# A change to a kernel

A Trainium2 kernel in raw Bass. Each change is traced through the code before it is run; then its result is given, and at the end why.

## The inputs

From the reference program:

~~~python
D_MODEL = 1024
BATCH = 1
SEQ = 256
DEPTH = 1
GRID_W = 64
CTX_LEN = 256
HEAD_DIM = 64
A_HEADS = 4
A_KV_HEADS = 2
A_WIDTH = A_HEADS * HEAD_DIM
A_KV_WIDTH = A_KV_HEADS * HEAD_DIM
HY_WIDTH = 256
HY_ORDER = 2
HY_IN = (HY_ORDER + 1) * HY_WIDTH
HY_BANDS = 16
HY_EMB_DIM = 1 + 2 * HY_BANDS
HY_HIDDEN = 64
HY_FILTER_CH = 2 * HY_ORDER * HY_WIDTH
HY_FAST_DECAY = 0.3
HY_SLOW_DECAY = 1.5
HY_TARGET = 1e-2
D_HEADS = 4
D_VALUE_DIM = 2 * HEAD_DIM
D_WIDTH = D_HEADS * D_VALUE_DIM
D_QK_WIDTH = D_HEADS * 2 * HEAD_DIM
MIX_WIDTH = A_WIDTH + HY_WIDTH + D_WIDTH
IN_SPLITS = (A_WIDTH, A_WIDTH + A_KV_WIDTH, A_WIDTH + 2 * A_KV_WIDTH, A_WIDTH + 2 * A_KV_WIDTH + HY_IN, A_WIDTH + 2 * A_KV_WIDTH + HY_IN + D_QK_WIDTH, A_WIDTH + 2 * A_KV_WIDTH + HY_IN + 2 * D_QK_WIDTH)
IN_WIDTH = A_WIDTH + 2 * A_KV_WIDTH + HY_IN + 2 * D_QK_WIDTH + D_WIDTH
D_FF = 2816
ROPE_THETA = 10000.0
Q_BLOCK = 128
EPS = 1e-6
DEPTH_2 = 2
HEAD_DIM_2 = D_MODEL // 16
SB_HEADS = 6
def setup_inputs(seed=0):
    out = dict(first_inputs(seed))
    for name, value in second_inputs(seed + 1).items():
        if name != "x":
            out[name + "_2"] = value
    return out
def setup_inputs(seed=0):
    import zlib
    import numpy as np
    out = dict(_drawn_inputs(seed))
    spreads = {}
    factors = {'norm1_g': 7.772,
     'norm2_g': 6.061,
     'qn_a': 8.0,
     'kn_a': 8.0,
     'qn_d': 8.0,
     'kn_d': 8.0,
     'lam_q1': 7.451,
     'lam_k1': 8.0,
     'lam_q2': 7.361,
     'lam_k2': 8.0,
     'hy_conv_b': 4.648,
     'hy_fb3': 5.408,
     'hy_freq': 8.0,
     'g_out': 6.52,
     'ffn_conv_b': 8.0,
     'sb_qn_g_2': 8.0,
     'sb_kn_g_2': 8.0,
     'ml_conv_b_2': 4.542,
     'ml_i_b_2': 64.0,
     'sg_vn_g_2': 64.0,
     'sg_b_2': 64.0,
     'out_g_2': 14.049,
     'norm2_g_2': 28.017}
    for name, (base, spread) in spreads.items():
        noise = np.random.default_rng([zlib.crc32(name.encode()), seed]).standard_normal(out[name].shape)
        drawn = base * np.exp(spread * noise) if base else spread * noise
        out[name] = jnp.asarray(drawn.astype(out[name].dtype))
    for name, factor in factors.items():
        out[name] = (out[name] * factor).astype(out[name].dtype)
    return out
~~~

## The kernel

This version passes the check below. Parts that the changes do not touch are left out, as marked.

~~~python
import math
from contextlib import ExitStack
import numpy as np
import concourse.bass as bass
from concourse import mybir
ALU = mybir.AluOpType
ACT = mybir.ActivationFunctionType
F32 = mybir.dt.float32
U32 = mybir.dt.uint32
AX = mybir.AxisListType
P = 128
D = 1024
KC = D // P
T = 256
TB = T // P
HD = 64
# ... lines 17 to 19 left out
X_COLS = A_COLS + 128 + 512
# ... lines 21 to 23 left out
IN_TILES = [(0, 384), (384, 384), (768, 512), (1280, 512), (1792, 256)]
# ... lines 25 to 29 left out
LAYERS = 2
# ... lines 31 to 33 left out
Z_COLS = 2444
# ... lines 35 to 41 left out
WSLOTS = 3
WSIZE = 4096
# ... lines 44 to 56 left out
MAIN = WSLOTS * WSIZE + 4096
# ... lines 58 to 63 left out
def gated_before(m):
    slots = PAIRS_U - 2 - FIRST_GATED
    return min(GBATCHES, max(0, -(-(m - FIRST_GATED) * GBATCHES // slots)))
# ... lines 67 to 79 stand in the diff
C1 = {}
_at = 0
for _name, _n in [("bmod", 48), ("n1g", 8), ("n2g", 8), ("hcw", 18), ("hcb", 6), ("gout", 8),
# ... lines 83 to 88 left out
for _name, _n in [("n1g", 8), ("n2g", 8), ("mcw", 24), ("mcb", 6), ("outg", 8), ("qg", 1), ("kg", 1),
# ... lines 90 to 93 left out
class Jobs:
    def __init__(self, full, free):
        self.full, self.free = full, free
        self.placed = [{} for _ in range(LAYERS + 1)]
# ... lines 98 to 104 left out
    def wait_full(self, eng, name):
        bank, n = self.where[name]
        eng.wait_ge(self.full[bank], n + 1)
    def wait_read(self, eng, name):
        bank, n = self.where[name]
        eng.wait_ge(self.free[bank], n + 1)
class Steps:
    def __init__(self, eng, sem):
        self.eng, self.sem, self.n = eng, sem, 0
    def __call__(self, ins):
        self.wait(self.later(ins))
    def later(self, ins):
        self.n += 1
        ins.then_inc(self.sem, 1)
# ... lines 119 to 121 left out
def build(nc, ins, out):
    ctx = ExitStack()
    with ctx:
# ... lines 125 to 131 left out
        jobs = Jobs(psum_full, psum_free)
        XT = sb("XT", [P, KC, T])
        HT = sb("HT", [P, KC, T])
        arena = sb("arena", [P, ARENA])
        WR = arena[:, 0:WSLOTS * WSIZE].rearrange("p (n c) -> p n c", n=WSLOTS)
        SQF = arena[:, WSLOTS * WSIZE:MAIN]
# ... lines 138 to 151 left out
        rstd = sb("rstd", [P, 2, T])
# ... lines 153 to 207 left out
        AC = view(cc_at + 4096, 2, 512)
# ... lines 209 to 211 left out
        CP2 = take(C2_COLS)
        wa_at = a_at[0]
        Z = take(TB, Z_COLS)
# ... lines 215 to 240 left out
        GR = [SQF[:, n * D:(n + 1) * D] for n in range(4)] + [take(D) for _ in range(RING - 4)]
# ... lines 242 to 246 left out
        RC = small[:, 80:82]
# ... lines 248 to 250 left out
        S1 = {n: sem(n) for n in (
            "consts_in", "x_in", "ctx_in", "silu_exp", "y_done", "filters_in", "windows_in", "rows_in", "params_in", "gain_in",
            "silu_c_ready", "x_squared", "ctx_squared", "sq_rooted", "normed", "h_ready", "sine_in",
            "sine_out", "filter_abs", "filter_norm", "lam_dots", "lam_exps", "heads_squared", "heads_mean",
# ... lines 255 to 262 stand in the diff
            "onehot", "g_stored", "w_first", "acts_in", "v_used", "row_acts", "yp_ready",
            "yp_used", "x_done", "rows_used")
        S2 = {n: sem(n) for n in LAYER_NAMES}
# ... lines 266 to 268 left out
        def s(name):
            return S1[name] if name in S1 else S2[name]
        def since(name):
            return now[0] * COUNTS.get(name, 0)
# ... lines 273 to 275 left out
        def begin_layer(layer):
            now[0] = layer
            jobs.stage(layer + 1)
        ctx.enter_context(nc.allow_non_contiguous_dma("layouts"))
        block = ctx.enter_context(nc.Block())
        loads, first_tile = [], []
# ... lines 282 to 289 left out
        def mod_rows(t):
            return SQF[:, 3072 + (t % 2) * 512:3584 + (t % 2) * 512] if t >= MODS_BEFORE_ATTENTION else \
# ... lines 292 to 306 left out
        def _(pe):
# ... lines 308 to 322 left out
            def weights(src, width):
                n = len(loads)
                if callable(src):
                    src = src(now[0])
                tile = {"src": src, "width": width, "n": n, "last": None}
# ... lines 328 to 334 left out
            def square_sums(name, slot, ready=None):
                ps = begin(name)
                for k in range(KC):
                    if ready and k % 2 == 0:
                        pe.wait_ge(ready[0], ready[1] + k // 2 + 1)
                    last = mm(ps[:, 0:T], ONES, SQ[:, slot, k, :], k == 0, k == KC - 1)
                end(last, name)
# ... lines 342 to 362 left out
            def token_job(name, w, lhs, b, c0, width, ready=None, banks=range(8)):
                ps = begin(name, banks)
                for k in range(KC):
                    if ready:
                        pe.wait_ge(ready[0], ready[1] + k + 1)
                    last = mm(ps[:, 0:width], lhs[:, k, b * P:(b + 1) * P], w[:, k, c0:c0 + width],
                              k == 0, k == KC - 1)
                end(last, name)
            def transposes(name, parts, rows=P, banks=range(8)):
                ps = begin(name, banks)
                for j, part in enumerate(parts):
                    last = pe.transpose(ps[0:rows, j * P:(j + 1) * P], part, IDENT)
                end(last, name)
# ... lines 376 to 455 left out
            for t in range(2):
                c0 = X_COLS + 384 * t
# ... lines 458 to 499 left out
            def values(i):
                kind, b, h = ITEMS[i]
                jobs.wait_read(pe, f"pt{i}")
                c, width = ((h // 2) * HD, HD) if kind == "A" else (128 + h * P, P)
# ... lines 504 to 585 left out
            def up(f):
                tile, w = weights(ins["w_up"][f], WSIZE)
                w = w.rearrange("p (k n) -> p k n", k=KC)
                channel_job(f"fa{f}", w, HT, [0, P], range(4), (s("h_ready"), KC + 1) if f == 0 else None)
                used_up.append(tile)
                channel_job(f"fv{f}", w, HT, [2 * P, 3 * P], range(4))
            def down(f):
                tile, w = weights(ins["w_down"][f], 2 * D)
# ... lines 594 to 610 left out
            down(FC // 2 - 1)
            jobs.wait_full(pe, "down3")
            for layer in range(LAYERS):
# ... lines 614 to 620 stand in the diff
                    w = w.rearrange("p (k n) -> p k n", k=KC)
                    for b in range(TB):
# ... lines 623 to 631 stand in the diff
                    for j in range(3):
# ... lines 633 to 638 stand in the diff
                mm(ps[:, 0:MLH], LE, LF[:, 0, :], True, True)
                mm(ps[:, MLH:2 * MLH], ONES, LF[:, 0, :], True, False)
                end(mm(ps[:, MLH:2 * MLH], LE, LF[:, 1, :], False, True), "bc")
                token_tile(0)
# ... lines 643 to 647 left out
                token_tile(1)
# ... lines 649 to 669 left out
                def sb_exponents(h):
                    pe.wait_ge(s("sb_spm"), since("sb_spm") + h + 1)
# ... lines 672 to 676 left out
                def sb_values(h):
                    pe.wait_ge(s("sb_w"), since("sb_w") + h + 1)
# ... lines 679 to 692 left out
                def scores_between():
                    pe.wait_ge(s("sbk_ready"), since("sbk_ready") + 1)
# ... lines 695 to 738 left out
                for g in range(4):
# ... lines 740 to 743 left out
                    open_job(f"lo{g}", g, out_tiles[g // 2][1], HT, [g % 2 * 256, g % 2 * 256 + P], range(4, KC))
                for g in (0, 1):
                    jobs.wait_read(pe, f"y2t{g}")
                for g in range(4):
                    if g % 2 == 1:
                        used_up.append(out_tiles[g // 2][0])
                    close_job(f"lo{g}", out_tiles[g // 2][1], HT, [g % 2 * 256, g % 2 * 256 + P], range(4))
                square_sums("ls2", 0, (s("l_squared"), since("l_squared") + 4))
                pe.wait_ge(s("keys_in"), since("keys_in") + 16)
                def sub_scores(t, b):
# ... lines 754 to 757 left out
                        last = mm(ps[:, j * NK:(j + 1) * NK], QP[:, 4 * t + j, b * P:(b + 1) * P],
                                  KEYS[:, (4 * t + j) * NK:(4 * t + j + 1) * NK], True, True)
# ... lines 760 to 767 stand in the diff
                        if j == 1:
                            used_up.append(tile)
                        channel_job(f"pq{2 * t + j}", w, XG, [j * 256, j * 256 + P],
                                    ready=(s("x_weighted"), since("x_weighted")) if t == 0 and j == 0 else None)
                        if t:
# ... lines 773 to 779 stand in the diff
                    for a in range(2):
                        if a == 1:
                            used_up.append(tile)
                        ps = begin(f"u{2 * q + a}", LOWER)
                        for x in range(2):
                            c = (2 * a + x) * P
                            for k in range(KC):
                                last = mm(ps[:, x * TD:(x + 1) * TD], w[:, k, c:c + P], HT[:, k, 0:TD],
# ... lines 788 to 806 left out
                def expert_values(q):
                    tile, w = weights(lambda layer: ins["peer_v_2"].rearrange("l e d -> (l e) d")[
# ... lines 809 to 818 left out
                    tile["last"] = (s("v_used"), since("v_used") + q + 1)
# ... lines 820 to 849 left out
        def _(act):
# ... lines 851 to 856 left out
            def copy_out(name, dst, src):
                jobs.wait_full(act, name)
                act.activation(dst, src, ACT.Copy).then_inc(psum_free[jobs.where[name][0]], 1)
            def bank(name):
                return psum[jobs.where[name][0]]
            def free(name):
                return psum_free[jobs.where[name][0]]
            act.wait_ge(s("params_in"), 32)
            act.activation(CE[:, :, :], CS[:, :, :], ACT.Exp, scale=-1.0).then_inc(s("silu_exp"), 1)
            def modulation_row(t):
# ... lines 867 to 869 left out
                act.activation(mod_rows(t), bank(f"modr{t}")[:, :], ACT.Copy).then_inc(free(f"modr{t}"), 1)
# ... lines 871 to 884 left out
            act.activation(SQ[:, 0, :, :], XT[:, :, :], ACT.Square).then_inc(s("x_squared"), 1)
            modulation_row(3)
            act.wait_ge(s("consts_in"), 16)
            root("sq_rooted", rstd[:, 0, :], lambda: jobs.wait_read(act, "ssx"))
# ... lines 889 to 891 left out
            root("sq_rooted", rstd[:, 1, :], lambda: jobs.wait_read(act, "ssc"))
# ... lines 893 to 932 left out
            for g in range(3):
                jobs.wait_full(act, f"ut{g}")
                act.activation(U[:, :, g * 256:(g + 1) * 256],
                               bank(f"ut{g}")[:, :].rearrange("p (b c) -> p b c", b=TB),
                               ACT.Copy).then_inc(free(f"ut{g}"), 1)
# ... lines 938 to 967 left out
            def scaled_out(name, dst, g, col):
                jobs.wait_full(act, name)
                for j in range(2):
                    last = act.activation(dst[:, 2 * g + j, :], bank(name)[:, j * T:(j + 1) * T], ACT.Copy,
                                          scale=col(2 * g + j))
                last.then_inc(free(name), 1)
            for g in (0, 1):
                scaled_out(f"yt{g}", HT, g, lambda c: CP[:, C1["gout"] + c:C1["gout"] + c + 1])
# ... lines 976 to 979 left out
            for g in (2, 3):
                scaled_out(f"yt{g}", HT, g, lambda c: CP[:, C1["gout"] + c:C1["gout"] + c + 1])
            for g in range(4):
                jobs.wait_read(act, f"wo{g}")
                act.activation(SQ[:, 0, 2 * g:2 * g + 2, :], XT[:, 2 * g:2 * g + 2, :], ACT.Square
                               ).then_inc(s("x_squared"), 1)
            root("sq_rooted", rstd[:, 0, :], lambda: jobs.wait_read(act, "ss2"))
            shifted(2, HT, 24)
# ... lines 988 to 992 left out
            for layer in range(LAYERS):
                for g in range(4):
                    jobs.wait_read(act, f"y{g}" if layer else f"down{g}")
                begin_layer(layer)
                def squares(g):
                    act.activation(SQ[:, 0, 2 * g:2 * g + 2, :], XT[:, 2 * g:2 * g + 2, :], ACT.Square
                                   ).then_inc(s("l_squared"), 1)
# ... lines 1000 to 1009 stand in the diff
                steps(act.activation(GA[:, 6:8, 0:MLH], GA[:, 6:8, 0:MLH], ACT.Exp, scale=-1.0))
                act.activation(GA[:, 6:8, 0:MLH], GA[:, 6:8, 0:MLH], ACT.Ln, bias=1.0).then_inc(s("gate_ln"), 1)
                jobs.wait_read(act, "z41")
                act.activation(Z[:, :, MLO0:MLO0 + 384], Z[:, :, MLO0:MLO0 + 384], ACT.Exp,
                               scale=-1.0).then_inc(s("o_exp"), 1)
                act.wait_ge(s("ml_conv"), since("ml_conv") + 1)
                act.activation(SQF[:, 0:1536], MQ.rearrange("p c t -> p (c t)"), ACT.Exp,
                               scale=-1.0).then_inc(s("ml_exp"), 1)
# ... lines 1018 to 1020 left out
                steps(act.activation(Z[:, :, SG0:SG0 + 512], Z[:, :, SG0:SG0 + 512], ACT.Gelu_apprx_tanh))
                act.activation(SQF[:, 3072:3584].rearrange("p (b c) -> p b c", b=TB),
                               Z[:, :, SG0 + 256:SG0 + 512], ACT.Square).then_inc(s("sg_squared"), 1)
# ... lines 1024 to 1027 left out
                act.activation(SQF[:, 1536:3072].rearrange("p (b c) -> p b c", b=TB), Z[:, :, 0:768],
                               ACT.Square).then_inc(s("sbk_squared"), 1)
                root("sbk_rooted", small[:, 0:32], lambda: act.wait_ge(s("sbk_mean"), since("sbk_mean") + 1))
                act.wait_ge(s("ml_d"), since("ml_d") + 1)
                act.activation(ML_W[:, :, :], ML_W[:, :, :], ACT.Exp, scale=-1.0).then_inc(s("ml_w"), 1)
                jobs.wait_read(act, "mt")
# ... lines 1034 to 1040 stand in the diff
                    for j in range(2):
                        c = C2["qg"] if 2 * g + j < 3 else C2["kg"]
                        last = act.activation(QK2[:, 2 * g + j, :], bank(name)[:, j * T:(j + 1) * T], ACT.Copy,
                                              scale=CP2[:, c:c + 1])
                    last.then_inc(free(name), 1)
                z_out(3, [1])
                for h in range(SBH):
                    jobs.wait_full(act, f"sz{h}")
                    last = steps.later(act.activation(SB_W[:, h, :], bank(f"sz{h}")[:, 0:384], ACT.Abs))
                    if h % 3 == 2:
                        steps.wait(last)
                        done = steps.later(act.activation(SB_W[:, h - 2:h + 1, :], SB_W[:, h - 2:h + 1, :],
                                                          ACT.Exp, scale=-1.0))
                steps.wait(done)
                for h in range(0, SBH, 2):
                    act.activation(SB_W[:, h:h + 2, :], SB_W[:, h:h + 2, :], ACT.Ln, bias=1.0
                                   ).then_inc(s("sb_exp"), 1)
                y2_squares = SQF[:, 0:2048].rearrange("p (b c) -> p b c", b=TB)
                act.wait_ge(s("y2_done"), since("y2_done") + 1)
# ... lines 1060 to 1062 left out
                for h in range(SBH):
                    jobs.wait_read(act, f"se{h}")
                    act.activation(SB_W[:, h, :], SB_W[:, h, :], ACT.Exp).then_inc(s("sb_wexp"), 1)
# ... lines 1066 to 1068 left out
                for h in range(SBH):
                    copy_out(f"so{h}", Y2[:, :, h * HD:(h + 1) * HD],
# ... lines 1071 to 1074 left out
                for g in (2, 3):
                    scaled_out(f"y2t{g}", HT, g, lambda c: CP2[:, C2["outg"] + c:C2["outg"] + c + 1])
                act.wait_ge(s("y2_mean"), since("y2_mean") + 2)
                act.activation(y2_stats[:, :, 0:SBH], y2_stats[:, :, 0:SBH], ACT.Sqrt).then_inc(s("y2_rooted"), 1)
                for g in (0, 1):
                    scaled_out(f"y2t{g}", HT, g, lambda c: CP2[:, C2["outg"] + c:C2["outg"] + c + 1])
                act.dma_start(KEYS, ins["peer_keys_2"][bass.ds(layer * P, P), :]).then_inc(s("keys_in"), 16)
# ... lines 1082 to 1084 left out
                root("l_rooted", rstd[:, 0, :], lambda: jobs.wait_read(act, "ls2"))
                def sub_scores(t, b):
                    name = f"sc{b}{t}"
                    jobs.wait_full(act, name)
                    act.activation(SC[:, b, t * 512:(t + 1) * 512], bank(name)[:, :], ACT.Copy,
                                   scale=RC[:, b:b + 1]).then_inc(free(name), 1)
                for t in range(4):
                    for j in range(2):
                        m = 2 * t + j
# ... lines 1094 to 1100 stand in the diff
                sub_scores(3, 0)
                def row_activations(g):
                    act.wait_ge(s("row_summed"), since("row_summed") + POOL_ROWS)
# ... lines 1104 to 1116 left out
                def gate_onehots(n):
                    act.wait_ge(s("onehot_raw"), since("onehot_raw") + n + 1)
                    for x in range(BATCH):
                        at = n * BATCH + x
                        rows = OH[:, 2 * (n % 2), x, :]
                        last = act.activation(rows, rows, ACT.Copy, scale=SELT[:, 2, at:at + 1])
                    last.then_inc(s("onehot"), 1)
                def gates_out(n):
                    jobs.wait_full(act, f"g{n}")
                    i = 2 * pairs_before(n)
                    act.activation(
                        WA[:, i:XTILES, n * BATCH:(n + 1) * BATCH].rearrange("p i t -> p t i"),
                        bank(f"g{n}")[:, :].rearrange("p (x i) -> p x i", x=BATCH)[:, :, i:XTILES], ACT.Copy
# ... lines 1130 to 1137 left out
                for m in range(PAIRS_U):
# ... lines 1139 to 1144 left out
                    if m == SELECT_AFTER + 1:
# ... lines 1146 to 1150 left out
                        act.wait_ge(s("gate_moved"), layer * 32 + 16)
# ... lines 1152 to 1162 left out
        def _(dve):
            begin_block()
            steps = Steps(dve, steps_dve)
            def bank(name):
                return psum[jobs.where[name][0]]
            def free(name):
                return psum_free[jobs.where[name][0]]
            def reading(name):
                jobs.wait_full(dve, name)
                return bank(name)
            def col(name, n=0):
                return CP[:, C1[name] + n:C1[name] + n + 1]
            def col2(name, n=0):
                return CP2[:, C2[name] + n:C2[name] + n + 1]
            def mean_square(name, slot):
                ps = reading(name)
                dve.tensor_scalar(rstd[:, slot, :], ps[:, 0:T], 1.0 / D, EPS, ALU.mult, ALU.add
                                  ).then_inc(free(name), 1)
# ... lines 1181 to 1272 left out
            def context_out(t):
                c0, width = IN_TILES[t]
# ... lines 1275 to 1390 left out
            for i in range(len(ITEMS) + 1):
# ... lines 1392 to 1406 left out
                if i == 10:
# ... lines 1408 to 1411 left out
                    dve.sem_inc(s("y_done"), 1)
# ... lines 1413 to 1423 left out
            dve.sem_inc(s("y_done"), 1)
# ... lines 1425 to 1435 left out
            for g in range(4):
                ps = reading(f"wo{g}")
                for j in range(2):
                    m = 2 * g + j
                    last = dve.scalar_tensor_tensor(XT[:, m, :], ps[:, j * T:(j + 1) * T], MOD[:, 16 + m, 0:1],
                                                    XT[:, m, :], ALU.mult, ALU.add)
# ... lines 1442 to 1444 left out
            mean_square("ss2", 0)
            normed_stream(2, HT, XT, 0, 2)
            def conv_gate(f):
                ps = reading(f"fa{f}")
                if f >= 2:
                    dve.wait_ge(s("gelu_a"), f - 1)
                for j in range(2):
                    c = 2 * f + j
                    a, src = AC[:, f % 2, j * T:(j + 1) * T], ps[:, j * T:(j + 1) * T]
                    steps(dve.tensor_scalar(a, src, col("fcw", FC + c), col("fcb", c), ALU.mult, ALU.add))
                    steps(dve.scalar_tensor_tensor(a[:, 1:T], src[:, 0:T - 1], col("fcw", c), a[:, 1:T],
                                                   ALU.mult, ALU.add))
                    last = dve.scalar_tensor_tensor(a[:, 0:T - 1], src[:, 1:T], col("fcw", 2 * FC + c),
# ... lines 1458 to 1462 left out
                dve.sem_inc(s("conv_a"), 1)
            def gate(f):
                ps = reading(f"fv{f}")
                dve.wait_ge(s("gelu_a"), f + 1)
                dve.tensor_tensor(GT[:, f % 2, :], ps[:, :], AG[:, f % 2, :], ALU.mult
# ... lines 1468 to 1473 stand in the diff
                gate(f - 1)
            gate(FC // 2 - 1)
            for n in range(4):
                ps = reading(f"down{n}")
                for j in range(2):
                    m = 2 * n + j
                    last = dve.scalar_tensor_tensor(XT[:, m, :], ps[:, j * T:(j + 1) * T], MOD[:, 40 + m, 0:1],
# ... lines 1481 to 1501 stand in the diff
                                  bc(CP2[:, C2["ifb"]:C2["ifb"] + 12].unsqueeze(1), P, TB, 12), ALU.add
# ... lines 1503 to 1520 stand in the diff
                                         ALU.min, ALU.subtract).then_inc(s("gate_lf"), 1)
                dve.wait_ge(s("o_exp"), since("o_exp") + 1)
                o = Z[:, :, MLO0:MLO0 + 384]
                steps(dve.tensor_scalar(o, o, 1.0, None, ALU.add))
                steps(dve.reciprocal(o, o))
                dve.wait_ge(s("ml_exp"), since("ml_exp") + 1)
                e = SQF[:, 0:1536]
                steps(dve.tensor_scalar(e, e, 1.0, None, ALU.add))
                steps(dve.reciprocal(e, e))
# ... lines 1530 to 1533 left out
                ps = reading("bc")
# ... lines 1535 to 1539 left out
                steps(dve.tensor_reduce(small[:, 24:32], heads(SQF[:, 3072:3584], 8), AX.X, ALU.add))
                ps = reading("at")
# ... lines 1542 to 1545 left out
                ps = reading("mt")
                dve.tensor_tensor(GA[:, 10:12, 0:MLH], ps[:, 0:12].rearrange("p (b h) -> p b h", b=TB), BC,
                                  ALU.add).then_inc(free("mt"), 1)
                dve.wait_ge(s("sbk_squared"), since("sbk_squared") + 1)
                steps(dve.tensor_reduce(small[:, 0:24], heads(SQF[:, 1536:3072], 24), AX.X, ALU.add))
                dve.tensor_scalar(small[:, 0:32], small[:, 0:32], 1.0 / HD, EPS, ALU.mult, ALU.add
                                  ).then_inc(s("sbk_mean"), 1)
# ... lines 1553 to 1562 left out
                dve.sem_inc(s("ml_d"), 1)
                dve.wait_ge(s("sbk_rooted"), since("sbk_rooted") + 1)
# ... lines 1565 to 1568 left out
                dve.tensor_tensor(zqk, zqk, bc(st.unsqueeze(3), P, TB, 12, HD), ALU.mult
                                  ).then_inc(s("sbk_ready"), 1)
# ... lines 1571 to 1623 left out
                dve.sem_inc(s("y2_done"), 1)
                for h in range(SBH + 1):
                    if h < SBH:
                        dve.wait_ge(s("sb_exp"), since("sb_exp") + h // 2 + 1)
# ... lines 1628 to 1630 left out
                    if h >= 1:
                        jobs.wait_read(dve, f"sz{h - 1}")
                        diagonal(SB_W[:, h - 1, :], LT).then_inc(s("sb_spm"), 1)
# ... lines 1634 to 1638 left out
                for h in range(SBH + 1):
                    if h < SBH:
                        name = f"se{h}"
                        ps = reading(name)
                        dve.tensor_scalar(SB_W[:, h, :], ps[:, 0:384], 0.0, None, ALU.min).then_inc(free(name), 1)
                    if h >= 1:
                        dve.wait_ge(s("sb_wexp"), since("sb_wexp") + h)
                        diagonal(SB_W[:, h - 1, :], LT).then_inc(s("sb_w"), 1)
                def normalise(part):
                    steps(dve.reciprocal(st[:, :, part], st[:, :, part]))
# ... lines 1649 to 1659 left out
                for g in range(4):
                    ps = reading(f"lo{g}")
                    x = XT[:, 2 * g:2 * g + 2, :]
                    dve.tensor_tensor(x, ps[:, :].rearrange("p (a t) -> p a t", a=2), x, ALU.add
                                      ).then_inc(free(f"lo{g}"), 1)
                    jobs.wait_read(dve, f"lo{g}")
# ... lines 1666 to 1685 stand in the diff
                    for r in range(2):
                        for what in ("max", "index", "replace")[:3 - r]:
# ... lines 1688 to 1742 left out
                def row_dots(first, count):
                    for n in range(first, first + count):
                        g, j = n // TOPK, n % RING
                        if n % TOPK == 0 or n == POOL_ROWS:
                            dve.wait_ge(s("rows_moved"), layer * (16 + RGROUPS * 16) + 16 + max(g + 1, 2) * 16)
                        dve.wait_ge(gathered[j], layer * slot_uses(j) + (n // RING + 1) * 16)
# ... lines 1749 to 1778 left out
                def row_sums(first, count):
                    for n in range(first, first + count):
# ... lines 1781 to 1785 left out
                        dve.wait_ge(gathered[j], layer * slot_uses(j) + (m // RING + 1) * 16)
# ... lines 1787 to 1791 left out
                        if n % TOPK == TOPK - 1:
                            dve.sem_inc(s("yp_ready"), 1)
# ... lines 1794 to 1814 left out
                for m in range(FIRST_GATED, PAIRS_U):
                    if gated_before(m):
                        gate_second(m)
                    for n in range(gated_before(m), gated_before(m + 1)):
# ... lines 1819 to 1821 left out
                        if n == GBATCHES - 1:
                            for last in range(GBATCHES - 4, GBATCHES):
                                jobs.wait_read(dve, f"g{last}")
                            dve.sem_inc(s("w_first"), 1)
# ... lines 1826 to 1829 left out
                dve.wait_ge(s("gate_moved"), layer * 32 + 32)
# ... lines 1831 to 1835 left out
                for g in range(4):
                    ps = reading(f"y{g}")
# ... lines 1838 to 1845 stand in the diff
            begin_block()
            def slot_uses(j):
                return len(range(j, 2 * ROWS, RING)) * 16
            for layer in range(LAYERS):
                begin_layer(layer)
                def move_out(n, src, name):
                    pool.dma_start(bounce[n], src[P - ROW_TOKENS:P, NSEL:2 * NSEL]).then_inc(s(name), 16)
                def move_in(n, dst, name):
                    pool.wait_ge(s(name), layer * 32 + 16)
                    pool.sem_inc(tick, 1)
# ... lines 1856 to 1861 left out
                def gathers(table, first, count):
                    rows = ins[table].rearrange("l e d -> (l e) d")
# ... lines 1864 to 1880 left out
                pool.wait_ge(s("rows_moved"), layer * (16 + RGROUPS * 16) + 16)
                pool.sem_inc(tick, 1)
# ... lines 1883 to 1888 left out
                pool.wait_ge(s("idx_moved"), layer * 32 + 32)
                pool.sem_inc(tick, 1)
                def row_product(n):
                    j = n % RING
                    pool.wait_ge(gathered[j], layer * slot_uses(j) + (n // RING + 1) * 16)
                    pool.sem_inc(tick, 1)
                    pool.tensor_tensor(GR[j], GR[j], XNG[:, 0, :], ALU.mult).then_inc(s("row_product"), 1)
                gathers("peer_u_2", 0, RING)
                pool.wait_ge(s("rows_moved"), layer * (16 + RGROUPS * 16) + 48)
                pool.sem_inc(tick, 1)
# ... lines 1899 to 1911 left out
        def _(sp):
            begin_block()
            def load(dst, src, name):
                sp.dma_start(dst, src).then_inc(s(name), 16)
            def stream(tile, before, src):
# ... lines 1917 to 1919 left out
                dst = WR[:, n % WSLOTS, 0:tile["width"]]
                if len(src.shape) == 3:
                    dst = dst.rearrange("p (a d) -> p a d", a=src.shape[1])
                sp.dma_start(dst, src).then_inc(weights_in[n % WSLOTS], 16)
            load(CS[:, :, :], ins["c"], "params_in")
            load(CP[:, :], ins["cols_1"], "params_in")
            for n, tile in enumerate(loads):
                stream(tile, loads[n - WSLOTS], tile["src"])
                if n == 0:
                    load(FW1[0:33, :], ins["hy_fw1"], "filters_in")
                    load(FW2[0:64, :], ins["hy_fw2"], "filters_in")
                if n == 1:
                    load(XT[:, :, :], ins["x"], "x_in")
                    load(KON[:, :], ins["consts"], "consts_in")
                if n == 2:
                    load(CT[:, :, :], ins["ctx"], "ctx_in")
                if n == 4:
                    load(RP[:, :], ins["rows_1"], "rows_in")
                    load(FW3[0:65, :], ins["hy_fw3"], "windows_in")
                    load(DECAY[:, :, :], ins["decay"], "windows_in")
                    load(DFT[:, :, :, :], ins["dft"], "windows_in")
# ... lines 1941 to 1953 stand in the diff
                        for g in range(4):
                            jobs.wait_full(sp, f"y{g}" if layer else f"down{g}")
                        load(WS.rearrange("p g t -> p (g t)"), ins["sg_w_2"][layer * P:(layer + 1) * P, :],
                             "layer_params_in")
            jobs.stage(LAYERS)
# ... lines 1959 to 1962 left out
def _tiles(w, width):
    k, n = w.shape
    return np.ascontiguousarray(w.reshape(k // P, P, n // width, width).transpose(2, 1, 0, 3)).reshape(
        n // width, P, (k // P) * width)
# ... lines 1967 to 2005 left out
def kernel(**inputs):
# ... lines 2007 to 2029 left out
    cols_2 = [cat([_columns(a["norm1_g_2"][l]), _columns(a["norm2_g_2"][l]), _columns(a["ml_conv_w_2"][l]),
# ... lines 2031 to 2058 left out
    ins = {k: nc.dram_tensor(f"in_{k}", v.shape, mybir.dt.from_np(v.dtype), kind="ExternalInput").ap()
# ... lines 2060 to 2064 left out
~~~

## The check

Each version is built for the chip and then run in the instruction-level simulator with its race detector on. The run must end, and the outputs must be finite and agree with the reference within bounds. A version can fail by a data race, a semaphore race, a deadlock, NaN or inf, wrong values, a read of memory that it has not written, or a refusal by the build. The simulator fills memory that was never written with NaN and refuses most reads of bytes that still belong to an earlier tile.

## Change 1, to the kernel above

~~~diff
--- before.py
+++ after.py
@@ -67,13 +67,13 @@
 def pairs_before(n):
     return next(m for m in range(PAIRS_U + 1) if gated_before(m) > n)
 COUNTS = dict.fromkeys((
-    "gate_in", "y2_done", "l_inverse", "sbk_squared", "sbk_mean", "sbk_rooted", "sbk_ready",
+    "gate_in", "y2_done", "sbk_squared", "sbk_mean", "sbk_rooted", "sbk_ready",
     "ml_conv", "ml_exp", "gate_ln", "gate_lf", "gate_a", "m_ready", "ml_d", "ml_w", "ml_v", "expm", "sg_squared",
     "sg_v", "o_exp", "ws_masked", "best_sub", "best_exp", "gate_ready", "w_first"), 1)
 COUNTS.update(dict.fromkeys(("sb_wexp", "sb_spm", "sb_w", "ml_d0", "ml_p"), 6))
 COUNTS.update(dict.fromkeys(("l_rooted", "ml_ready", "y2_squared", "y2_mean", "y2_rooted", "y2_ready"), 2))
 COUNTS.update(dict.fromkeys(("onehot_raw", "onehot", "g_stored"), GBATCHES))
-COUNTS.update(layer_params_in=32, keys_in=16, l_squared=8, l_normed=KC + 4, x_weighted=KC, column_ready=1, sb_exp=3,
+COUNTS.update(columns_in=16, layer_params_in=16, keys_in=16, l_squared=8, l_normed=4, x_weighted=KC, z_weighted=KC, mq_scaled=6, column_ready=2, l_inverse=2, sb_exp=3,
               idx_ready=4, row_product=POOL_ROWS, row_summed=POOL_ROWS, v_used=XQ, row_acts=RGROUPS,
               acts_in=sum(gated_before(m) > 0 for m in range(PAIRS_U)), yp_ready=RGROUPS, yp_used=RGROUPS - 1,
               rows_used=2 * ROWS - POOL_ROWS)
@@ -255,8 +255,8 @@
             "heads_rooted", "heads_ready", "score_max", "probs_mixed", "yf_ready", "y_squared", "y_mean",
             "y_rooted", "y_ready", "conv_a", "gelu_a", "gated")}
         LAYER_NAMES = (
-            "layer_params_in", "keys_in", "gate_in", "sb_wexp", "y2_done", "l_squared", "l_rooted",
-            "l_normed", "x_weighted", "l_inverse", "column_ready", "sbk_squared", "sbk_mean", "sbk_rooted", "sbk_ready", "sb_exp", "sb_spm", "sb_w",
+            "columns_in", "layer_params_in", "keys_in", "gate_in", "sb_wexp", "y2_done", "l_squared", "l_rooted",
+            "l_normed", "x_weighted", "l_inverse", "column_ready", "z_weighted", "mq_scaled", "sbk_squared", "sbk_mean", "sbk_rooted", "sbk_ready", "sb_exp", "sb_spm", "sb_w",
             "ml_conv", "ml_exp", "ml_ready", "gate_ln", "gate_lf", "gate_a", "m_ready", "ml_d0", "ml_d",
             "ml_w", "ml_p", "ml_v", "expm", "sg_squared", "sg_v", "o_exp", "ws_masked", "y2_squared", "y2_mean",
             "y2_rooted", "y2_ready", "best_sub", "best_exp", "idx_ready", "row_product", "row_summed", "rows_moved", "onehot_raw", "idx_moved", "gate_ready", "gate_moved",
@@ -614,7 +614,9 @@
                 begin_layer(layer)
                 turn.clear()
                 first_tile.append(len(loads))
-                square_sums("ls1", 0, (s("l_squared"), since("l_squared")))
+                def inverse_columns(n):
+                    pe.wait_ge(s("l_inverse"), since("l_inverse") + n)
+                    transposes(f"rc{n}", [rstd[:, 0, b * P:(b + 1) * P] for b in range(TB)])
                 def token_tile(t, between=lambda: None):
                     c0, width = Z_TILES[t]
                     tile, w = layer_weights("w_in_2", KC * c0, KC * width)
@@ -623,9 +625,9 @@
                         if b == TB - 1:
                             between()
                             used_up.append(tile)
-                        token_job(f"z{t}{b}", w, HT, b, 0, width, (s("l_normed"), since("l_normed")) if (t, b) == (4, 0) else None,
+                        token_job(f"z{t}{b}", w, HT, b, 0, width, (s("z_weighted"), since("z_weighted")) if (t, b) == (4, 0) else None,
                                   (6, 7) if (t, b) in ((3, 1), (2, 0), (2, 1)) else range(8))
-                token_tile(4)
+                token_tile(4, between=lambda: square_sums("ls1", 0, (s("l_squared"), since("l_squared"))))
                 for t in range(2):
                     tile, w = layer_weights("w_in_2", KC * (Z_COLS + 384 * t), KC * 384)
                     w = w.rearrange("p (k n) -> p k n", k=KC)
@@ -633,6 +635,8 @@
                         if j == 2:
                             used_up.append(tile)
                         channel_job(f"mq{3 * t + j}", w, HT, [j * P])
+                        if (t, j) == (0, 0):
+                            inverse_columns(1)
                 token_tile(5)
                 pe.wait_ge(s("gate_lf"), since("gate_lf") + 1)
                 ps = begin("bc")
@@ -760,8 +764,7 @@
                     end(last, name)
                 for t in range(4):
                     if t == 1:
-                        pe.wait_ge(s("l_inverse"), since("l_inverse") + 1)
-                        transposes("rc2", [rstd[:, 0, b * P:(b + 1) * P] for b in range(TB)])
+                        inverse_columns(2)
                     tile, w = layer_weights("peer_wq_2", t * WSIZE, WSIZE)
                     w = w.rearrange("p (k n) -> p k n", k=KC)
                     for j in range(2):
@@ -773,7 +776,7 @@
                             sub_scores(t - 1, 1 - j)
                 sub_scores(3, 1)
                 sub_scores(3, 0)
-                pe.wait_ge(s("l_normed"), since("l_normed") + KC + 4)
+                pe.wait_ge(s("l_normed"), since("l_normed") + 4)
                 def expert_scores(q):
                     tile, w = weights(lambda layer: ins["peer_ut_2"][bass.ds(layer * (XQ * P) + q * P, P), :], WSIZE)
                     w = w.rearrange("p (k n) -> p k n", k=KC)
@@ -1000,10 +1003,14 @@
                 def z_out(t, blocks=range(TB)):
                     c0, width = Z_TILES[t]
                     for b in blocks:
-                        copy_out(f"z{t}{b}", Z[:, b, c0:c0 + width], bank(f"z{t}{b}")[:, 0:width])
+                        name = f"z{t}{b}"
+                        jobs.wait_full(act, name)
+                        act.activation(Z[:, b, c0:c0 + width], bank(name)[:, 0:width], ACT.Copy,
+                                       scale=RC[:, b:b + 1]).then_inc(free(name), 1)
                 for g in range(4):
                     squares(g)
                 root("l_rooted", rstd[:, 0, :], lambda: jobs.wait_read(act, "ls1"))
+                act.wait_ge(s("column_ready"), since("column_ready") + 1)
                 z_out(4)
                 act.wait_ge(s("gate_in"), since("gate_in") + 1)
                 steps(act.activation(GA[:, 6:8, 0:MLH], GA[:, 4:6, MLH:2 * MLH], ACT.Abs))
@@ -1034,7 +1041,7 @@
                 act.activation(GA[:, 12:14, 0:MLH], GA[:, 10:12, 0:MLH], ACT.Exp,
                                scale=-1.0).then_inc(s("expm"), 1)
                 z_out(3, [0])
-                act.wait_ge(s("layer_params_in"), since("layer_params_in") + 32)
+                act.wait_ge(s("columns_in"), since("columns_in") + 16)
                 for g in range(3):
                     name = f"sqk{g}"
                     jobs.wait_full(act, name)
@@ -1094,7 +1101,7 @@
                         copy_out(f"pq{m}", QP[:, 2 * m:2 * m + 2, :],
                                  bank(f"pq{m}")[:, :].rearrange("p (a t) -> p a t", a=2))
                         if t == 1 and j == 0:
-                            act.wait_ge(s("column_ready"), since("column_ready") + 1)
+                            act.wait_ge(s("column_ready"), since("column_ready") + 2)
                         if t:
                             sub_scores(t - 1, 1 - j)
                 sub_scores(3, 1)
@@ -1468,6 +1475,11 @@
                                   ).then_inc(s("gated"), 1)
                 dve.wait_ge(s("gated"), f + 1)
                 dve.sem_inc(free(f"fv{f}"), 1)
+            def weighted(layer, g):
+                dve.wait_ge(S2["columns_in"], layer * 16 + 16)
+                for k in (2 * g, 2 * g + 1):
+                    dve.tensor_scalar(HT[:, k, :], XT[:, k, :], col2("n1g", k), None, ALU.mult
+                                      ).then_inc(S2["z_weighted"], 1)
             conv_gate(0)
             for f in range(1, FC // 2):
                 conv_gate(f)
@@ -1481,21 +1493,27 @@
                                                     XT[:, m, :], ALU.mult, ALU.add)
                 last.then_inc(free(f"down{n}"), 1)
                 jobs.wait_read(dve, f"down{n}")
+                weighted(0, n)
             for layer in range(LAYERS):
                 begin_layer(layer)
                 def slot_uses(j):
                     return len(range(j, 2 * ROWS, RING)) * 16
-                def layer_norm(n, gain):
+                def inverse(n):
                     mean_square(f"ls{n}", 0)
                     dve.wait_ge(s("l_rooted"), since("l_rooted") + n)
-                    steps(dve.reciprocal(rstd[:, 0, :], rstd[:, 0, :]))
-                    for k in range(KC):
-                        dve.scalar_tensor_tensor(HT[:, k, :], XT[:, k, :], col2(gain, k), rstd[:, 0, :],
-                                                 ALU.mult, ALU.mult).then_inc(s("l_normed"), 1)
-                dve.wait_ge(s("layer_params_in"), since("layer_params_in") + 32)
-                layer_norm(1, "n1g")
+                    dve.reciprocal(rstd[:, 0, :], rstd[:, 0, :]).then_inc(s("l_inverse"), 1)
+                    dve.wait_ge(s("l_inverse"), since("l_inverse") + n)
+                def inverse_columns(n):
+                    ps = reading(f"rc{n}")
+                    dve.tensor_copy(RC, ps[:, 0:T].rearrange("p (b t) -> p b t", b=TB)[:, :, 0]
+                                    ).then_inc(free(f"rc{n}"), 1)
+                    jobs.wait_read(dve, f"rc{n}")
+                    dve.sem_inc(s("column_ready"), 1)
+                inverse(1)
+                dve.wait_ge(s("layer_params_in"), since("layer_params_in") + 16)
                 dve.tensor_tensor(WS[:, :, :], WS[:, :, :], bc(LE.unsqueeze(1), P, 4, P), ALU.mult
                                   ).then_inc(s("ws_masked"), 1)
+                inverse_columns(1)
                 jobs.wait_read(dve, "z40")
                 jobs.wait_read(dve, "z41")
                 dve.tensor_tensor(GA[:, 4:6, 0:12], Z[:, :, IF0:IF0 + 12],
@@ -1503,18 +1521,19 @@
                                   ).then_inc(s("gate_in"), 1)
                 for c in range(6):
                     name = f"mq{c}"
-                    ps = reading(name)
+                    src = SQF[:, 2048 + c % 2 * T:2048 + (c % 2 + 1) * T]
+                    dve.tensor_tensor(src, reading(name)[:, 0:T], rstd[:, 0, :], ALU.mult).then_inc(free(name), 1)
+                    jobs.wait_read(dve, name)
                     m = MQ[:, c, :]
-                    steps(dve.tensor_scalar(m, ps[:, 0:T], col2("mcw", 18 + c), col2("mcb", c), ALU.mult, ALU.add))
+                    steps(dve.tensor_scalar(m, src, col2("mcw", 18 + c), col2("mcb", c), ALU.mult, ALU.add))
                     for back in (1, 2, 3):
-                        last = dve.scalar_tensor_tensor(m[:, back:T], ps[:, 0:T - back],
+                        last = dve.scalar_tensor_tensor(m[:, back:T], src[:, 0:T - back],
                                                         col2("mcw", (3 - back) * 6 + c), m[:, back:T],
                                                         ALU.mult, ALU.add)
                         if back < 3:
                             steps(last)
-                    last.then_inc(free(name), 1)
-                for c in range(6):
-                    jobs.wait_read(dve, f"mq{c}")
+                    last.then_inc(s("mq_scaled"), 1)
+                dve.wait_ge(s("mq_scaled"), since("mq_scaled") + 6)
                 dve.sem_inc(s("ml_conv"), 1)
                 dve.wait_ge(s("gate_ln"), since("gate_ln") + 1)
                 dve.scalar_tensor_tensor(LF, GA[:, 4:6, MLH:2 * MLH], 0.0, GA[:, 6:8, 0:MLH],
@@ -1666,20 +1685,13 @@
                     for k in (2 * g, 2 * g + 1):
                         dve.tensor_scalar(XG[:, k, :], XT[:, k, :], col2("n2g", k), None, ALU.mult
                                           ).then_inc(s("x_weighted"), 1)
-                mean_square("ls2", 0)
-                dve.wait_ge(s("l_rooted"), since("l_rooted") + 2)
-                dve.reciprocal(rstd[:, 0, :], rstd[:, 0, :]).then_inc(s("l_inverse"), 1)
-                dve.wait_ge(s("l_inverse"), since("l_inverse") + 1)
+                inverse(2)
                 dve.wait_ge(s("x_weighted"), since("x_weighted") + KC)
                 for g in range(4):
                     dve.tensor_tensor(HT[:, 2 * g:2 * g + 2, :], XG[:, 2 * g:2 * g + 2, :],
                                       bc(rstd[:, 0, :].unsqueeze(1), P, 2, T), ALU.mult
                                       ).then_inc(s("l_normed"), 1)
-                ps = reading("rc2")
-                dve.tensor_copy(RC, ps[:, 0:T].rearrange("p (b t) -> p b t", b=TB)[:, :, 0]
-                                ).then_inc(free("rc2"), 1)
-                jobs.wait_read(dve, "rc2")
-                dve.sem_inc(s("column_ready"), 1)
+                inverse_columns(2)
                 LOW = -3.0e38
                 def top16(lists):
                     done = [0] * len(lists)
@@ -1838,8 +1850,9 @@
                     x = XT[:, 2 * g:2 * g + 2, :]
                     dve.tensor_tensor(x, ps[:, :].rearrange("p (a t) -> p a t", a=2), x, ALU.add
                                       ).then_inc(free(f"y{g}"), 1)
-                for g in range(4):
                     jobs.wait_read(dve, f"y{g}")
+                    if layer + 1 < LAYERS:
+                        weighted(layer + 1, g)
             dve.sem_inc(s("x_done"), 1)
         @block.gpsimd
         def _(pool):
@@ -1941,13 +1954,13 @@
                 if n == 5:
                     load(GAIN, ins["gains_1"], "gain_in")
                 for layer in range(LAYERS):
-                    if n == first_tile[layer] - 3:
+                    if n == first_tile[layer] - 1:
                         if layer == 0:
                             sp.wait_ge(s("gated"), FC // 2)
                         else:
                             sp.wait_ge(s("x_weighted"), since("x_weighted") + KC)
                         now[0] = layer
-                        load(CP2[:, :], ins["cols_2"][layer * P:(layer + 1) * P, :], "layer_params_in")
+                        load(CP2[:, :], ins["cols_2"][layer * P:(layer + 1) * P, :], "columns_in")
                     if n == first_tile[layer] + 1:
                         now[0] = layer
                         jobs.stage(layer)
~~~

### Trace

1. Hunks in the diff's order.
   - `COUNTS`: `columns_in=16`, `layer_params_in` 32→16, `l_normed` 12→4, `z_weighted=8`, `mq_scaled=6`, `column_ready` 1→2, `l_inverse` 1→2.
   - `LAYER_NAMES`: three new semaphores.
   - PE: `ls1` moves between `z40` and `z41`; `inverse_columns(1)` follows `mq0`; `z40` waits on `z_weighted`; `rc2` goes through the helper; the `l_normed` wait becomes +4.
   - ACT: `z_out` scales by `RC`; waits on `column_ready` +1 and +2, and on `columns_in`.
   - DVE: `weighted` writes HT from XT and CP2; `inverse`, `inverse_columns`; the `mq` loop stages through `SQF[:, 2048:2560]`; `weighted(layer + 1, g)` in the `y` loop.
   - SP: the CP2 load moves from `first_tile - 3` to `first_tile - 1`, on its own semaphore.

2. Algebra. HT used to hold x·gain·rstd; it now holds x·gain. Token-major z has tokens on partitions, so `scale=RC[:, b:b + 1]` restores rstd. `ONES` sums give the same rstd row on every partition, so column 0 of each 128×128 transpose is rstd per token. `mq` is channel-major: `reading(name)[:, 0:T]` times `rstd[:, 0, :]` is right, and it precedes both the taps and the bias, so shifted tokens carry their own rstd. `z_out` is the only printed route from z banks into Z; some of its calls are left out.

3. Semaphore totals per layer.
   - `z_weighted`: 4 calls × 2 = 8. Layer 0 waits 1..8, layer 1 waits 9..16.
   - `l_inverse`: `inverse(1)` and `inverse(2)`, 2. Layer 1 waits 3 and 4.
   - `column_ready`: 2, waits 1, 2, then 3, 4.
   - `l_normed`: four group products, 4; PE waits 4, then 8.
   - `mq_scaled`: 6; waits 6, 12.
   - `columns_in`: one DMA of 16; `layer * 16 + 16` gives 16, 32. `layer_params_in`: only WS remains, 16.
   All agree. Using `S2[...]` with an explicit layer avoids a stale `now[0]` when `weighted(1, g)` runs during layer 0.

4. Can the CP2 load deadlock at layer 0? SP streams tile `first_tile[0]-1`, the last down tile, then waits `gated` ≥ 11. The gates need only tiles that are already streamed. DVE issues all gates before `reading("down0")`, and only then `weighted(0, 0)` waits for 16. SP depends on nothing that follows, so no cycle forms. The `gated` wait that protected CP2's aliased bytes is unchanged.

5. Layer 1's CP2. SP's `now[0]` is 0 there, so the wait is `x_weighted` ≥ 8, the end of layer 0's `n2g` reads. Earlier CP2 readers on ACT (`qg`, `outg`) run before `lo{g}`: PE waits for `y2t` reads, and DVE reads `lo` before weighting. Thus the DMA follows them. Layer 0's ACT wait for 16 also precedes the second increment causally. CP2 is taken before `wa_at = a_at[0]`, so arena space marked there starts after it.

6. HT overwrites. At layer 0, `weighted(0, 0)` follows `reading` of `fv10` and `down0`; the Trainium skill states that matmuls complete in program order, so the up matmuls reading HT have ended. At layer 1, `reading("y0")` covers every earlier `u` matmul likewise. XT is read only after `jobs.wait_read(dve, f"down{n}")` or `y{g}`, which closes the same-engine read-after-write that page warns about for VectorE. ACT's squares only read XT.

7. Could PE and the evacuators block each other? PE order is z40, ls1, z41, mq0, rc1, mq1..mq5. rc1 needs `l_inverse`, which needs ls1 and ACT's root. ACT's root needs only ls1 read. DVE then waits for WS, which SP loads after tile `first_tile+1` and after `down`/`y` are full. rc1 read gives `column_ready`, ACT frees z40 and z41, and DVE goes on to mq0. Only five jobs are open when rc1 begins, against eight banks; the remaining mq jobs may wait for a bank, but ACT and DVE free z40, z41 and mq0 without needing them. `begin` itself is left out.

8. SBUF staging in `SQF[:, 2048:2560]`. c=0 writes 2048:2304, c=1 2304:2560, c=2 reuses the first. Each write is followed by `jobs.wait_read(dve, name)` before the taps. Is c=0's last tap finished before c=2 writes? During c=1, DVE waits on later instructions of its own (`mq1` read and three `steps`), and VectorE is strict FIFO; the last tap of c=0 precedes them. For c=5, `mq_scaled` reaches 6 before `ml_conv`.

9. Others on those bytes. ACT's `SQF[:, 1536:3072]` square comes after its `ml_conv` wait. `SQF[:, 0:1536]` and 3072:3584 are disjoint. From layer 0, `GR[2]` is 2048:3072: the printed row loops wait on `gathered[j]` in DVE; ACT's row sums are before its `l_rooted`, which DVE has waited for. ls1 reads SQ slot 0; whether SQ is a view of SQF is unseen, but slot 1 is not read by ls1 and ls1 is complete anyway.

10. RC and rstd lifetimes. RC, `small[:, 80:82]`, is now live from rc1 at least to `z_out(3, [1])`. Printed `small` writes in that span are 0:32. Other slices of `small`, and `y2_stats`, are left out. The rc2 rewrite follows all z evacuations through y2 and lo; layer 1's rc1 rewrite follows layer 0's `sub_scores` through `l_rooted`. rstd slot 0 stays live through mq; its next writer, `mean_square("ls2", 0)`, comes behind DVE's `jobs.wait_read(dve, name)` after each mq multiply, and PE's transpose ended before `reading("rc1")`.

11. Removed waits. DVE's old 32-count wait covered CP2 and WS: CP2 is now covered in `weighted`, WS by `layer_params_in` +16. `sqk` scaling waits on `columns_in`. No printed reader still expects 32 or `KC + 4`. Operands are legal: one PSUM input per VectorE instruction, and all printed slices start at partition 0.

12. Weighing. No printed line gives a race, a cycle or a wrong factor. The riskiest new access is the DVE write to `SQF[:, 2048:2560]`, closed against ACT by `act.wait_ge(s("ml_conv"), ...)` and in the loop by the `mq` waits. The residual risk is RC's longer lifetime and unseen users of the changed semaphores. The forecast is a pass.

Verdict before the run: it passes the check (chance of passing: 81 in 100).

### Result

The version passed the check. It also gave the right result on a Trainium2 chip.

## Why change 1 passed

A near version failed with a semaphore race:

~~~text
SemaphoreRace: SP (I-16326) increments semaphore 157:layer_params_in from 16 to 32 and is not ordered after DVE (I-10643)'s wait for it >= 16, which can be met by SP (I-16317) (incremented it to 16) and also by this update: on hardware the wait may pass after either.
~~~

From that version to this one (the hunks that bear on the fault; 2 others are left out):

~~~diff
--- before.py
+++ after.py
@@ -74,5 +74,5 @@
 COUNTS.update(dict.fromkeys(("l_rooted", "ml_ready", "y2_squared", "y2_mean", "y2_rooted", "y2_ready"), 2))
 COUNTS.update(dict.fromkeys(("onehot_raw", "onehot", "g_stored"), GBATCHES))
-COUNTS.update(layer_params_in=32, keys_in=16, l_squared=8, l_normed=4, x_weighted=KC, z_weighted=KC, mq_scaled=6, column_ready=2, l_inverse=2, sb_exp=3,
+COUNTS.update(columns_in=16, layer_params_in=16, keys_in=16, l_squared=8, l_normed=4, x_weighted=KC, z_weighted=KC, mq_scaled=6, column_ready=2, l_inverse=2, sb_exp=3,
               idx_ready=4, row_product=POOL_ROWS, row_summed=POOL_ROWS, v_used=XQ, row_acts=RGROUPS,
               acts_in=sum(gated_before(m) > 0 for m in range(PAIRS_U)), yp_ready=RGROUPS, yp_used=RGROUPS - 1,
@@ -1477,5 +1477,5 @@
                 dve.sem_inc(free(f"fv{f}"), 1)
             def weighted(layer, g):
-                dve.wait_ge(S2["layer_params_in"], layer * 32 + 16)
+                dve.wait_ge(S2["columns_in"], layer * 16 + 16)
                 for k in (2 * g, 2 * g + 1):
                     dve.tensor_scalar(HT[:, k, :], XT[:, k, :], col2("n1g", k), None, ALU.mult
@@ -1511,7 +1511,8 @@
                     dve.sem_inc(s("column_ready"), 1)
                 inverse(1)
-                dve.wait_ge(s("layer_params_in"), since("layer_params_in") + 32)
+                dve.wait_ge(s("layer_params_in"), since("layer_params_in") + 16)
                 dve.tensor_tensor(WS[:, :, :], WS[:, :, :], bc(LE.unsqueeze(1), P, 4, P), ALU.mult
                                   ).then_inc(s("ws_masked"), 1)
+                inverse_columns(1)
                 jobs.wait_read(dve, "z40")
                 jobs.wait_read(dve, "z41")
@@ -1523,6 +1524,4 @@
                     src = SQF[:, 2048 + c % 2 * T:2048 + (c % 2 + 1) * T]
                     dve.tensor_tensor(src, reading(name)[:, 0:T], rstd[:, 0, :], ALU.mult).then_inc(free(name), 1)
-                    if c == 0:
-                        inverse_columns(1)
                     jobs.wait_read(dve, name)
                     m = MQ[:, c, :]
@@ -1962,5 +1961,5 @@
                             sp.wait_ge(s("x_weighted"), since("x_weighted") + KC)
                         now[0] = layer
-                        load(CP2[:, :], ins["cols_2"][layer * P:(layer + 1) * P, :], "layer_params_in")
+                        load(CP2[:, :], ins["cols_2"][layer * P:(layer + 1) * P, :], "columns_in")
                     if n == first_tile[layer] + 1:
                         now[0] = layer
~~~

The change lets DVE start on CP2 before WS has arrived: `weighted` reads CP2 for `n1g`, while the WS load comes later. The weakest place is therefore which semaphore increment each wait can be met by.

In the near version both loads raised `layer_params_in`, and `weighted` waited for `layer * 32 + 16`. The message names exactly that: SP's update from 16 to 32 (I-16326) was not ordered after DVE's wait for >= 16 (I-10643), which SP's I-16317 was meant to meet. The two increments are likely the CP2 and WS loads. The rule is the message's: an update that could also meet a wait must be ordered after it, or after the increments that the wait counted.

Here CP2 alone raises `columns_in`, so nothing else can reach 16. Its next increment, in layer 1, follows SP's wait on `x_weighted` + KC, which DVE signals after its own `weighted` waits. `layer_params_in` now carries only WS; its layer 1 load follows `jobs.wait_full(sp, ...)` on the `y` jobs.

The lines also differ in `inverse_columns(1)`. The near version called it under `if c == 0:`, after `jobs.wait_read(dve, "z40")`, while ACT frees `z40` only after `column_ready`. That looks like a wait cycle as well (the message does not report it). Here it precedes that wait.

The trace in hindsight. Step 3 with step 5 decided it: `columns_in` gives 16 then 32, and layer 1's load follows `x_weighted`. Step 5 orders ACT's wait before the second increment but leaves DVE's wait, and `layer_params_in` across layers, unstated.

Step 7 is false in "Only five jobs are open when rc1 begins": `ls1` was already read before `l_inverse`, so z40, z41, mq0 and rc1 make four. Step 11 is unproven in "all printed slices start at partition 0": `src[P - ROW_TOKENS:P, NSEL:2 * NSEL]` need not (`ROW_TOKENS` is left out), though the new operands do.

Step 10 (other `small` slices), step 9 (SQ, row sums) and step 7 (`begin`) lean on left-out lines. The pass leaves no reported race there in simulation, and the chip gave the right result.

To carry over. When a change waits on part of a semaphore's per-layer count so that it can start before the rest has loaded, check that every later increment is ordered after that wait or after the increments that it counts, or give the early load its own semaphore.
